# A change to a kernel

A Trainium2 kernel in Tile. Each change is traced through the code before it is run; then its result is given, and at the end why.

## The inputs

From the reference program:

~~~python
D_MODEL = 1024
BATCH = 1
SEQ = 256
DEPTH = 1
EPS = 1e-6
NEG = -1e30
SGU_WIDTH = 1024
SGU_GROUPS = 8
SGU_GROUP_DIM = SGU_WIDTH // SGU_GROUPS
CHUNK = 128
ATT_HEADS = 8
ATT_HEAD_DIM = 128
ATT_WIDTH = ATT_HEADS * ATT_HEAD_DIM
MOBA_BLOCK = 256
MOBA_TOPK = 3
Q_BLOCK = 64
NUM_BUCKETS = 32
MAX_DISTANCE = 128
IN_WIDTH = 2 * SGU_WIDTH + 3 * ATT_WIDTH
N_BRANCH = 2
MEM_LEN = 256
X_HEADS = 4
X_HEAD_DIM = 128
X_WIDTH = X_HEADS * X_HEAD_DIM
N_GROUPS = 8
EXPERTS_PER_GROUP = 8
N_EXPERTS = N_GROUPS * EXPERTS_PER_GROUP
TOP_K_EXPERTS = 2
EXPERT_HIDDEN = 512
MOE_BLOCK = 256
kernel_name = 'hybrid_sgu_moba_hmoe_block'
_drawn_inputs = setup_inputs
def setup_inputs(seed: int = 0) -> dict:
    key = jax.random.key(seed)
    ks = jax.random.split(key, 32)
    f32 = jnp.float32
    L = DEPTH
    D = D_MODEL
    def nrm(k, shape, scale):
        return jax.random.normal(k, shape, f32) * scale
    return {
        'x': nrm(ks[0], (BATCH, SEQ, D), 1.0),
        'mem': nrm(ks[1], (BATCH, MEM_LEN, D), 1.0),
        'norm_mix': 1.0 + nrm(ks[2], (L, D), 0.1),
        'w_in': nrm(ks[3], (L, D, IN_WIDTH), D ** -0.5),
        'w_gate': nrm(ks[4], (L, D, N_BRANCH * D), D ** -0.5),
        'b_gate': nrm(ks[5], (L, N_BRANCH * D), 0.1),
        'sgu_norm': 1.0 + nrm(ks[6], (L, SGU_WIDTH), 0.1),
        'w_spatial': nrm(ks[7], (L, SGU_GROUPS, CHUNK, CHUNK), CHUNK ** -0.5),
        'b_spatial': 1.0 + nrm(ks[8], (L, SGU_GROUPS, CHUNK), 0.1),
        'w_branch_a': nrm(ks[9], (L, SGU_WIDTH, D), SGU_WIDTH ** -0.5),
        'w_branch_b': nrm(ks[10], (L, ATT_WIDTH, D), ATT_WIDTH ** -0.5),
        'rel_bias': nrm(ks[11], (NUM_BUCKETS, ATT_HEADS), 0.3),
        'w_o': nrm(ks[12], (L, D, D), D ** -0.5),
        'norm_x': 1.0 + nrm(ks[13], (L, D), 0.1),
        'norm_mem': 1.0 + nrm(ks[14], (L, D), 0.1),
        'w_xq': nrm(ks[15], (L, D, X_WIDTH), D ** -0.5),
        'w_xkv': nrm(ks[16], (L, D, 2 * X_WIDTH), D ** -0.5),
        'w_xo': nrm(ks[17], (L, X_WIDTH, D), X_WIDTH ** -0.5),
        'norm_ffn': 1.0 + nrm(ks[18], (L, D), 0.1),
        'w_router_group': nrm(ks[19], (L, D, N_GROUPS), D ** -0.5),
        'b_router_group': nrm(ks[20], (L, N_GROUPS), 0.01),
        'w_router_expert': nrm(ks[21], (L, D, N_EXPERTS), D ** -0.5),
        'b_router_expert': nrm(ks[22], (L, N_EXPERTS), 0.01),
        'w_e_gate': nrm(ks[23], (L, N_EXPERTS, D, EXPERT_HIDDEN), D ** -0.5),
        'w_e_up': nrm(ks[24], (L, N_EXPERTS, D, EXPERT_HIDDEN), D ** -0.5),
        'w_e_down': nrm(ks[25], (L, N_EXPERTS, EXPERT_HIDDEN, D), EXPERT_HIDDEN ** -0.5),
        'norm_final': 1.0 + nrm(ks[26], (D,), 0.1),
    }
def setup_inputs(seed=0):
    import zlib
    import numpy as np
    out = dict(_drawn_inputs(seed))
    spreads = {}
    factors = {'norm_x': 3.729, 'b_router_group': 12.647, 'b_router_expert': 7.508}
    for name, (base, spread) in spreads.items():
        noise = np.random.default_rng([zlib.crc32(name.encode()), seed]).standard_normal(out[name].shape)
        drawn = base * np.exp(spread * noise) if base else spread * noise
        out[name] = jnp.asarray(drawn.astype(out[name].dtype))
    for name, factor in factors.items():
        out[name] = (out[name] * factor).astype(out[name].dtype)
    return out
~~~

## The kernel

This version passes the check below. Parts that the changes do not touch are left out, as marked.

~~~python
import math
from contextlib import ExitStack
import numpy as np
import concourse.bass as bass
import concourse.tile as tile
from concourse import mybir
from concourse.masks import make_identity
from concourse._compat import with_exitstack
F32 = mybir.dt.float32
F32R = mybir.dt.float32r
BF16 = mybir.dt.bfloat16
I32 = mybir.dt.int32
AF = mybir.ActivationFunctionType
ALU = mybir.AluOpType
AX = mybir.AxisListType
PSUM = bass.MemoryType.PSUM
DRAM = bass.MemoryType.DRAM
P = 128
D = 1024
T = 256
KC = D // P
EPS = 1e-6
NEG = -1e30
NE, NG, EPG = 64, 8, 8
EH = 512
SLOTS = 32
GE = 4
NGRP = NE // GE
HEADS, XHEADS = 8, 4
NBIG = 20
NBIG2 = 3
WARM0, WARM = 11, 16
CAPS = (9, 12, 14, 15, 13)
SPLIT_BUFS, SPLIT_K = 3, 4
MAGIC = float(0x5F3759DF)
PACKED = [("v", 4), ("u", 4), ("wa", 4), ("g", 8), ("k", 4), ("q", 4), ("va", 4), ("wb", 4), ("wo", 4),
          ("xk", 2), ("xq", 2), ("xv", 2), ("xo", 2)]
def _dense_index(name, i):
    base = 0
    for n, c in PACKED:
        if n == name:
            return base + i
        base += c
ORDER = [(n, i) for n, c in (("v", 4), ("u", 4), ("g", 8), ("va", 4)) for i in range(c)]
# ... lines 45 to 48 left out
def block_kernel(ctx, tc, x, xt, mem, memt, wp, par, wrp, brt, wsp, bsp, rel, oneh, gfin, weg, weu, wed, out):
    nc = tc.nc
    V, S, G, PE = nc.vector, nc.scalar, nc.gpsimd, nc.tensor
    const = ctx.enter_context(tc.tile_pool(name="const", bufs=1))
    big = ctx.enter_context(tc.tile_pool(name="big", bufs=NBIG))
    dram = ctx.enter_context(tc.tile_pool(name="dram", bufs=1, space=DRAM))
    live = {"w": 0, "a": 0, "x": 0}
    made = [0]
    extra = []
    def slot(name, shape=(P, 2048), dtype=F32, kind="a"):
        live[kind] += 1
        made[0] += 1
        assert live["w"] + live["a"] <= NBIG, (name, live)
        pool = extra[0] if kind == "x" else big
        return pool.tile(list(shape), dtype, tag="big", name=f"{name}_{made[0]}")
    def drop(n=1, kind="a"):
        live[kind] -= n
    pieces = [(wp[_dense_index(name, i)], (P, 2048)) for name, i in ORDER]
    def up_pieces(w, g, h):
        ws = w[g * GE:(g + 1) * GE].rearrange("e (p k) n -> p e k n", p=P)[:, :, 4 * h:4 * h + 4, :]
        if g == 0 and h == 0 and w is weg:
            return [(ws[:, :, k], (P, GE, EH)) for k in range(4)]
        return [(ws[:, e], (P, 4, EH)) for e in range(GE)]
    def down_pieces(g):
        ws = wed[g * GE:(g + 1) * GE].rearrange("e (j p) n -> p e j n", p=P)
        if g + 1 < NGRP:
            return [(ws[:, e, 2 * h:2 * h + 2], (P, 2, D)) for h in range(2) for e in range(GE)]
        halves = [(ws[:, e, 2 * h:2 * h + 2, n * 512:(n + 1) * 512], (P, 2, 512))
                  for n in range(2) for h in range(2 - n) for e in range(GE)]
        return halves + [(ws[:, e, j, 512:], (P, 512)) for j in (2, 3) for e in range(GE)]
    for g in range(NGRP):
        for h in range(2):
            pieces += up_pieces(weg, g, h) + up_pieces(weu, g, h)
        pieces += down_pieces(g)
    loaded = {}
    nxt, used, cap = [0], [0], [6]
    def pump():
        while nxt[0] < len(pieces):
            if extra and live["x"] < NBIG2:
                kind = "x"
            elif live["w"] < cap[0] and live["w"] + live["a"] < NBIG:
                kind = "w"
            else:
                break
            src, shape = pieces[nxt[0]]
            t = slot("w", shape, kind=kind)
            nc.sync.dma_start(t, src)
            loaded[nxt[0]] = (t, kind)
            nxt[0] += 1
    taken = []
    def take():
        i = used[0]
        used[0] += 1
        t, kind = loaded.pop(i)
        taken.append(kind)
        return t
    def done():
        while taken:
            live[taken.pop()] -= 1
        pump()
    h = const.tile([P, 2, D], F32, name="h")
    prm = const.tile([P, 56], F32, name="prm")
    nc.sync.dma_start(prm, par)
    g_mix, g_x, g_mem, g_sgu, g_ffn, b_gate = (
        prm[:, 0:8], prm[:, 8:16], prm[:, 16:24], prm[:, 24:32], prm[:, 32:40], prm[:, 40:56])
    xT = slot("xT", (P, KC, T))
    for c in range(4):
        if c % 2 == 0:
            loaded[c // 2] = (slot("w", kind="w"), "w")
        cs = slice(c % 2 * 1024, c % 2 * 1024 + 1024)
        nc.sync.dma_start(xT[:, 2 * c:2 * c + 2], xt[:, 2 * c:2 * c + 2])
        nc.sync.dma_start(loaded[c // 2][0][:, cs], pieces[c // 2][0][:, cs])
    nxt[0] = 2
    cap[0] = 3
    pump()
    nc.sync.dma_start(h, x.rearrange("(t p) d -> p t d", p=P))
    cap[0] = 6
    pump()
    ident = const.tile([P, P], F32, name="ident")
    make_identity(nc, ident)
    ss4, ss3 = const.tile([P, 2, 2], F32, name="ss4"), const.tile([P, 2], F32, name="ss3")
    lg = const.tile([P, 2, 72], F32, name="lg")
    brB = const.tile([P, 72], F32, name="brB")
    warm = const.tile([P, 1], F32, name="warm")
    S.activation(warm, ident[:, 0:1], AF.Gelu_apprx_tanh)
    def keep_warm(ps, n):
        for _ in range(n):
            PE.matmul(ps[:, :P], ident, ident, start=True, stop=True)
    def rsqrt_of(pool, ss, n, name, rest=None):
        w = ss.shape[1]
        m = pool.tile([P, w], F32, tag="rs_m", name="rs_m", bufs=2)
        m3 = pool.tile([P, w], F32, tag="rs_3", name="rs_3", bufs=2)
        t = pool.tile([P, w], F32, tag="rs_t", name="rs_t", bufs=2)
        u = pool.tile([P, w], F32, tag="rs_u", name="rs_u", bufs=2)
        y = pool.tile([P, w], F32, tag=name, name=name, bufs=1)
        if rest is None:
            V.tensor_scalar(m, ss, 1.0 / n, EPS, op0=ALU.mult, op1=ALU.add)
        else:
            V.scalar_tensor_tensor(m, ss, 1.0 / n, rest, op0=ALU.mult, op1=ALU.add)
        V.tensor_scalar(y.bitcast(I32), m.bitcast(I32), -0.5, MAGIC, op0=ALU.mult, op1=ALU.add)
        V.tensor_scalar(m3, m, -27.0 / 1024.0, None, op0=ALU.mult)
        def squared(by):
            for c in range(w):
                cs = slice(c, c + 1)
                V.scalar_tensor_tensor(t[:, cs], y[:, cs], y[:, cs], by[:, cs], op0=ALU.mult, op1=ALU.mult)
        squared(m)
        V.scalar_tensor_tensor(u, t, -10.0 / 3.0, t, op0=ALU.add, op1=ALU.mult)
        V.scalar_tensor_tensor(y, u, 5.0, y, op0=ALU.add, op1=ALU.mult)
        squared(m3)
        V.scalar_tensor_tensor(y, t, 0.5625, y, op0=ALU.add, op1=ALU.mult)
        return y
    with ExitStack() as ph:
        spl = ph.enter_context(tc.tile_pool(name="spl", bufs=SPLIT_BUFS))
        sm = ph.enter_context(tc.tile_pool(name="sm", bufs=2))
        acc = ph.enter_context(tc.tile_pool(name="acc", bufs=4, space=PSUM))
        tpp = ph.enter_context(tc.tile_pool(name="tpp", bufs=2, space=PSUM))
        atp = ph.enter_context(tc.tile_pool(name="atp", bufs=2, space=PSUM))
        def one(name, shape, dtype=F32):
            return sm.tile(list(shape), dtype, tag=name, name=name, bufs=1)
        newest = [None, None]
        def after_split():
            both = ExitStack()
            for ins in newest:
                both.enter_context(tc.issue_after(ins.ins))
            return both
        def split(src, shape):
            hi = spl.tile(shape, F32R, tag="hi", name="hi")
            lo = spl.tile(shape, F32R, tag="lo", name="lo")
            newest[0] = S.activation(hi, src, AF.Copy)
            newest[1] = V.tensor_sub(lo, src, hi.bitcast(F32))
            return hi, lo
        def parts(hi, lo, src, scale=None):
            if scale is None:
                a = S.activation(hi, src, AF.Copy)
                v = V.tensor_sub(lo, src, hi.bitcast(F32))
            else:
                a = S.activation(hi, src, AF.Copy, scale=scale)
                v = V.scalar_tensor_tensor(lo, src, scale, hi.bitcast(F32), op0=ALU.mult, op1=ALU.subtract)
            return a, v
        def to_features(xs, gam, hi, lo):
            for kp in range(KC // 2):
                tp = tpp.tile([P, 2, T], F32, tag="tp", name="tp")
                for j in range(2):
                    k = 2 * kp + j
                    for t in range(2):
                        PE.transpose(tp[:, j, t * P:(t + 1) * P], xs[:, t, k * P:(k + 1) * P], ident)
                for j in range(2):
                    k = 2 * kp + j
                    parts(hi[:, k], lo[:, k], tp[:, j], gam[:, k:k + 1])
        def mx_tile(name):
            return sm.tile([P, 2, T], F32, tag="mx", name=name, bufs=3)
        def squares(src, ss):
            junk = mx_tile("junk")
            S.activation(junk.rearrange("p a b -> p (a b)").bitcast(BF16), src, AF.Square, accum_out=ss)
        def row_of(r, name):
            rp = tpp.tile([P, T], F32, tag="tp", name="rp")
            for t in range(2):
                PE.matmul(rp[:, t * P:(t + 1) * P], r[:, t:t + 1].to_broadcast([P, P]), ident, start=True, stop=True)
            row = sm.tile([P, T], F32, tag="row", name=name, bufs=1)
            S.activation(row, rp, AF.Copy)
            return row[:, None, :].to_broadcast([P, 2, T])
        def feature_out(c, xh, xl, evac):
            w = take().rearrange("p (k n) -> p k n", k=KC)
            ps = acc.tile([P, 2, T], F32, tag="acc", name="acc")
            for m in range(2):
                for k0 in range(0, KC, 2 * SPLIT_K):
                    wh, wl = split(w[:, k0:k0 + 2 * SPLIT_K, m * P:(m + 1) * P], [P, 2 * SPLIT_K, P])
                    for k in range(k0, k0 + 2 * SPLIT_K):
                        PE.matmul(ps[:, m], wh[:, k - k0], xh[:, k], start=(k == 0), stop=False)
                        PE.matmul(ps[:, m], wh[:, k - k0], xl[:, k], start=False, stop=False)
                        PE.matmul(ps[:, m], wl[:, k - k0], xh[:, k], start=False, stop=(k == KC - 1))
            done()
            evac(c, ps)
        def token_out(c, kpieces, xh, xl, evac, before=None):
            ps = [acc.tile([P, 512], F32, tag="acc", name="acc") for _ in range(2)]
# ... lines 224 to 241 left out
        if WARM0:
            keep_warm(acc.tile([P, 512], F32, tag="acc", name="idle"), WARM0)
        xh, xl = slot("xh", (P, KC, T), F32R), slot("xl", (P, KC, T), F32R)
        rows = {}
        def x_parts(k0, k1):
            for k in range(k0, k1):
                rows["last"] = parts(xh[:, k], xl[:, k], xT[:, k], g_mix[:, k:k + 1])
# ... lines 249 to 254 left out
        G.affine_select(wspt, wspt, pattern=[[0, 8], [1, P]], compare_op=ALU.is_ge, fill=0.0, base=0,
                        channel_multiplier=-1)
        vg = slot("vg", (P, 2, D))
        ssv = one("ssv", [P, 2])
        def v_evac(c, t, ps):
            S.activation(vg[:, t, c * 512:(c + 1) * 512], ps, AF.Gelu_apprx_tanh, scale=rows["x"][:, t:t + 1])
        def input_rms():
            ssx = one("ssx", [P, 2])
            for t in range(2):
                squares(h[:, t], ssx[:, t:t + 1])
            rows["x"] = rsqrt_of(sm, ssx, D, "rx")
            rows["xB"] = row_of(rows["x"], "rxB")
# ... lines 267 to 270 left out
        def between(k):
            if k == 4:
                with after_split():
                    input_rms()
                    for t in range(2):
                        v_evac(0, t, ps0[t])
# ... lines 277 to 284 left out
        def u_evac(c, ps):
            t = mx_tile("ut")
            V.tensor_tensor(t, ps, rxB, op=ALU.mult)
            S.activation(uT[:, 2 * c:2 * c + 2], t, AF.Gelu_apprx_tanh)
# ... lines 289 to 291 left out
        oht = sm.tile([P, 384], F32, tag="s", name="oht", bufs=4)[:32]
        nc.sync.dma_start(relt, rel)
        nc.sync.dma_start(oht, oneh)
        bp = atp.tile([HEADS, 384], F32, tag="at", name="bp")
        PE.matmul(bp, relt, oht, start=True, stop=True)
        bs = sm.tile([P, 384], F32, tag="s", name="bs", bufs=4)[:HEADS]
        V.tensor_copy(bs[:, :256], bp[:, :256])
        V.memset(bs[:, 256:], NEG)
        brow = dram.tile([HEADS, 384], F32, name="brow")
        skew = dram.tile([HEADS, P, 384], F32, name="skew")
        bias = slot("bias", (P, HEADS, 256))
        nc.sync.dma_start(brow, bs)
        nc.sync.dma_start(skew, bass.AP(tensor=brow.tensor, offset=brow.offset, ap=[[384, HEADS], [0, P], [1, 384]]))
        nc.sync.dma_start(bias, bass.AP(tensor=skew.tensor, offset=skew.offset + 127,
                                        ap=[[383, P], [P * 384, HEADS], [1, 256]]))
        gates = [slot("g0", (P, KC, T)), slot("g1", (P, KC, T))]
        def gate_evac(c, ps):
            t = mx_tile("gt")
            V.tensor_tensor(t, ps, rxB, op=ALU.mult)
            for m in range(2):
                k = 2 * c + m
                S.activation(gates[k // 8][:, k % 8], t[:, m], AF.Sigmoid, bias=b_gate[:, k:k + 1])
        uh, ul = slot("uh", (P, KC, T), F32R), slot("ul", (P, KC, T), F32R)
        def sgu_mix(gp):
            mp = atp.tile([P, 2, T], F32, tag="at", name="mp")
# ... lines 317 to 333 left out
        def va_evac(c, t, ps):
            S.activation(va[:, t, c * 512:(c + 1) * 512], ps, AF.Copy, scale=rx[:, t:t + 1])
# ... lines 336 to 339 left out
        def k_evac(c, ps):
            V.tensor_tensor(kT[:, 2 * c:2 * c + 2], ps, rxB, op=ALU.mult)
        def q_evac(c, ps):
            V.tensor_tensor(qT[:, 2 * c:2 * c + 2], ps, rxB, op=ALU.mult)
# ... lines 344 to 346 left out
        def scores(hd):
            sp = atp.tile([P, 384], F32, tag="at", name="sp")
            PE.matmul(sp[:, :256], qT[:, hd, P:], kT[:, hd, :], start=True, stop=True)
            PE.matmul(sp[:, 256:], qT[:, hd, :P], kT[:, hd, :P], start=True, stop=True)
            s = sm.tile([P, 384], F32, tag="s", name="s", bufs=4)
            V.scalar_tensor_tensor(s[:, :256], sp[:, :256], sc, bias[:, hd], op0=ALU.mult, op1=ALU.add)
            V.scalar_tensor_tensor(s[:, 256:], sp[:, 256:], sc, bias[:, hd, P:], op0=ALU.mult, op1=ALU.add)
            nm = sm.tile([P, 2], F32, tag="nm", name="nm")
            V.tensor_reduce(nm[:, 0:1], s[:, :256], axis=AX.X, op=ALU.max, negate=True)
            V.tensor_reduce(nm[:, 1:2], s[:, 256:], axis=AX.X, op=ALU.max, negate=True)
            su = sm.tile([P, 2], F32, tag="su", name="su")
            S.activation(s[:, :256], s[:, :256], AF.Exp, bias=nm[:, 0:1], accum_out=su[:, 0:1])
            S.activation(s[:, 256:], s[:, 256:], AF.Exp, bias=nm[:, 1:2], accum_out=su[:, 1:2])
            ri = sm.tile([P, 2], F32, tag="ri", name="ri")
# ... lines 361 to 364 left out
        def mix_values(hd):
            s = probs.pop(hd)
            pt = tpp.tile([P, 384], F32, tag="tp", name="pt")
            PE.transpose(pt[:, :P], s[:, 256:], ident)
            PE.transpose(pt[:, P:256], s[:, :P], ident)
            PE.transpose(pt[:, 256:], s[:, P:256], ident)
            pT = sm.tile([P, 384], F32, tag="s", name="pT", bufs=4)
            S.activation(pT, pt, AF.Copy)
            op = atp.tile([P, T], F32, tag="at", name="op")
            PE.matmul(op, va[:, 0, hd * P:(hd + 1) * P], pT[:, :256], start=True, stop=False)
            PE.matmul(op[:, P:], va[:, 1, hd * P:(hd + 1) * P], pT[:, 256:], start=False, stop=True)
            parts(ah[:, hd], al[:, hd], op)
        def ya_evac(c, ps):
            cs = slice(2 * c, 2 * c + 2)
            V.tensor_mul(gates[0][:, cs], gates[0][:, cs], ps)
# ... lines 380 to 401 left out
        def merge(c, ps):
            cs = slice(2 * c, 2 * c + 2)
            t = mx_tile("mt")
            V.tensor_mul(t, ps, gates[1][:, cs])
            V.tensor_add(t, t, gates[0][:, cs])
            parts(mh[:, cs], ml[:, cs], t)
# ... lines 408 to 410 left out
        def add_h(c, t, ps):
            V.tensor_add(h[:, t, c * 512:(c + 1) * 512], h[:, t, c * 512:(c + 1) * 512], ps)
# ... lines 413 to 429 left out
        def kx_evac(c, ps):
            V.tensor_tensor(kxT[:, 2 * c:2 * c + 2], ps, rmB, op=ALU.mult)
# ... lines 432 to 441 left out
        V.tensor_scalar(rys, ry, sc, None, op0=ALU.mult)
        qx = slot("qx")[:, :1024].rearrange("p (h t) -> p h t", h=XHEADS)
        wr = []
        for n in range(2):
            half = sm.tile([P, 384], F32, tag="s", name="wr", bufs=4)[:, :4 * 72].rearrange("p (k n) -> p k n", k=4)
# ... lines 447 to 450 left out
        def xscores(hd):
            sp = atp.tile([P, 2, T], F32, tag="at", name="xsp")
            for t in range(2):
                PE.matmul(sp[:, t], qx[:, hd, t * P:(t + 1) * P], kxT[:, hd], start=True, stop=True)
            nm = sm.tile([P, 2], F32, tag="nm", name="xnm")
# ... lines 456 to 458 left out
            su = sm.tile([P, 2], F32, tag="su", name="xsu")
# ... lines 460 to 462 left out
            ri = sm.tile([P, 2], F32, tag="ri", name="xri")
# ... lines 464 to 476 left out
        for hd in range(XHEADS):
            pr = probs.pop(hd)
            pt = tpp.tile([P, 2, T], F32, tag="tp", name="xpt")
# ... lines 480 to 484 left out
            op = atp.tile([P, T], F32, tag="at", name="xop")
# ... lines 486 to 489 left out
        lps = [atp.tile([P, 72], F32, tag="at", name="lp") for _ in range(2)]
        def h3_squares(n):
            for t in range(2):
                junk = acc.tile([P, 512], F32, tag="acc", name="junk3")
                S.activation(junk, h[:, t, n * 512:(n + 1) * 512], AF.Square, accum_out=ss4[:, t, n:n + 1])
        def turn(kp):
            tp = tpp.tile([P, 2, T], F32, tag="tp", name="tp3")
            turned[kp] = mx_tile("x3T")
            for j in range(2):
                k = 2 * kp + j
                for t in range(2):
                    PE.transpose(tp[:, j, t * P:(t + 1) * P], h[:, t, k * P:(k + 1) * P], ident)
                if j == 0:
                    V.tensor_scalar(turned[kp][:, j], tp[:, j], g_ffn[:, k:k + 1], None, op0=ALU.mult)
                else:
                    S.activation(turned[kp][:, j], tp[:, j], AF.Copy, scale=g_ffn[:, k:k + 1])
        turned = {}
        def logits(kp):
            for j in range(2):
                k = 2 * kp + j
                for t in range(2):
                    mm = PE.matmul(lps[t], turned[kp][:, j, t * P:(t + 1) * P], wr[k],
                                   start=(k == 0), stop=(k == KC - 1))
            return mm
        def between(k):
            if k:
                turn(0)
                turn(1)
                h3_squares(0)
                V.tensor_scalar(ss3, ss4[:, :, 0], 1.0 / D, EPS, op0=ALU.mult, op1=ALU.add)
# ... lines 520 to 529 left out
        mm = logits(3)
        for t in range(2):
            V.scalar_tensor_tensor(lg[:, t], lps[t], r3[:, t:t + 1], brB, op0=ALU.mult, op1=ALU.add)
        if WARM:
            with tc.issue_after(mm.ins):
                keep_warm(acc.tile([P, 512], F32, tag="acc", name="idle"), WARM)
    extra.append(ctx.enter_context(tc.tile_pool(name="big2", bufs=NBIG2)))
    mo = ctx.enter_context(tc.tile_pool(name="mo", bufs=1))
    ps_g = ctx.enter_context(tc.tile_pool(name="ps_g", bufs=1, space=PSUM))
    ps_u = ctx.enter_context(tc.tile_pool(name="ps_u", bufs=1, space=PSUM))
    ps_a = ctx.enter_context(tc.tile_pool(name="ps_a", bufs=1, space=PSUM))
    ps_t = ctx.enter_context(tc.tile_pool(name="ps_t", bufs=2, space=PSUM))
    def mt(name, shape, dtype=F32, bufs=1):
        return mo.tile(list(shape), dtype, tag=name, name=name, bufs=bufs)
    pump()
    iom = mt("iom", [P, 2, 8])
    G.iota(iom, pattern=[[0, 2], [-1, 8]], base=8, channel_multiplier=0, allow_small_or_imprecise_dtypes=True)
    low = mt("low", [P, 8, 8])
    G.memset(low, 1.0)
    G.affine_select(low, low, pattern=[[1, 8], [-1, 8]], compare_op=ALU.is_gt, fill=0.0, base=0, channel_multiplier=0)
    ios = mt("ios", [P, SLOTS])
    G.iota(ios, pattern=[[1, SLOTS]], base=1, channel_multiplier=0, allow_small_or_imprecise_dtypes=True)
    io128 = mt("io128", [P, P])
    G.iota(io128, pattern=[[1, P]], base=1, channel_multiplier=0, allow_small_or_imprecise_dtypes=True)
    io64 = mt("io64", [P, NE])
    G.iota(io64, pattern=[[-1, NE]], base=NE, channel_multiplier=0, allow_small_or_imprecise_dtypes=True)
    tri = mt("tri", [P, 2, P], BF16)
    G.memset(tri, 1.0)
# ... lines 558 to 560 left out
    def bc8(a):
        return a.to_broadcast([P, 2, 8])
    gm = mt("gm", [P, 2, 1])
    V.tensor_reduce(gm, gl, axis=AX.X, op=ALU.max)
    gc = mt("gc", [P, 2, 8])
    V.tensor_tensor(gc, gl, bc8(gm), op=ALU.is_ge)
    V.tensor_mul(gc, gc, iom)
    gb = mt("gb", [P, 2, 1])
    V.tensor_reduce(gb, gc, axis=AX.X, op=ALU.max)
    og = mt("og", [P, 2, 8])
    V.tensor_tensor(og, gc, bc8(gb), op=ALU.is_equal)
# ... lines 572 to 575 left out
    V.tensor_tensor(ev, el.rearrange("p t (g j) -> p t g j", g=8), og[:, :, :, None].to_broadcast(sq8), op=ALU.mult)
    V.tensor_reduce(es, ev.rearrange("p t g j -> p t j g"), axis=AX.X, op=ALU.add)
    mine, other = es[:, :, :, None].to_broadcast(sq8), es[:, :, None, :].to_broadcast(sq8)
    V.tensor_tensor(ev, other, mine, op=ALU.is_equal)
    V.tensor_tensor(ev2[:, :, :, 1], other, mine, op=ALU.is_gt)
    V.tensor_tensor(ev, ev, low[:, None, :, :].to_broadcast(sq8), op=ALU.mult)
    V.tensor_reduce(ahead, ev2.rearrange("p t j a i -> p t j (a i)"), axis=AX.X, op=ALU.add)
    wt = mt("wt", [P, 2, NE])
    ab = mt("ab", [P, 2, NE], BF16)
# ... lines 585 to 587 left out
    rp = ps_u.tile([P, 3, NE], F32, tag="u", name="rp")
    PE.matmul(rp[:, 0], tri[:, 1], ab[:, 0], start=True, stop=True)
    PE.matmul(rp[:, 1], tri[:, 0], ab[:, 0], start=True, stop=False)
    PE.matmul(rp[:, 1], tri[:, 1], ab[:, 1], start=False, stop=True)
    PE.matmul(rp[:, 2], tri[:, 0], ab[:, 0], start=True, stop=False)
    PE.matmul(rp[:, 2], tri[:, 0], ab[:, 1], start=False, stop=True)
    rk = mt("rk", [P, 2, NE])
    def pick(g):
        gt = mt("gt", [P, 2, P])
        for t in range(2):
            x = rk[:, t, g * GE:(g + 1) * GE]
            V.tensor_tensor(gt[:, t].rearrange("p (e s) -> p e s", e=GE), x[:, :, None].to_broadcast([P, GE, SLOTS]),
                            ios[:, None, :].to_broadcast([P, GE, SLOTS]), op=ALU.is_equal)
        return gt
    for es_ in (slice(0, GE), slice(GE, NE)):
        V.scalar_tensor_tensor(rk[:, :, es_], rp[:, 0:2, es_], 1.0, ab[:, :, es_], op0=ALU.add, op1=ALU.mult)
        if es_.start == 0:
            gt = pick(0)
    g3b = g_ffn[:, :, None].to_broadcast([P, KC, P])
    def gather_chunks(xg, gt, k0, size):
        ks = slice(k0, k0 + size)
        xp = ps_t.tile([P, size, P], F32, tag="t", name="xp")
        for k in range(size):
            for t in range(2):
                PE.matmul(xp[:, k], h[:, t, (k0 + k) * P:(k0 + k + 1) * P], gt[:, t], start=(t == 0), stop=(t == 1))
        V.tensor_tensor(xg[:, ks], xp, g3b[:, ks], op=ALU.mult)
    def gather(gt):
        xg = mt("xg", [P, KC, P])
        for k0 in (0, 4):
            gather_chunks(xg, gt, k0, 4)
        return xg
    def by_slot(gt, gw):
        cp = ps_t.tile([P, T + 1], F32, tag="t", name="cp")
        for t in range(2):
            PE.transpose(cp[:, t * P:(t + 1) * P], gw[:, t], ident)
        for t in range(2):
            PE.matmul(cp[:, T:], gt[:, t], r3[:, t:t + 1], start=(t == 0), stop=(t == 1))
        cw = mt("cw", [P, T + 1], bufs=2)
        S.activation(cw, cp, AF.Copy)
        return cw
    def weigh(g, gt):
        gw = mt("gw", [P, 2, P])
        for t in range(2):
            w = wt[:, t, g * GE:(g + 1) * GE]
            G.tensor_tensor(gw[:, t].rearrange("p (e s) -> p e s", e=GE),
                            gt[:, t].rearrange("p (e s) -> p e s", e=GE),
                            w[:, :, None].to_broadcast([P, GE, SLOTS]), op=ALU.mult)
        return by_slot(gt, gw)
    silu = [None]
    def hidden(ws, pg, pu, cw):
        sg, hd, hT = ws[:, 0:512], ws[:, 512:1024], ws[:, 1024:1536].rearrange("p (j n) -> p j n", j=4)
        silu[0] = S.activation(sg, pg, AF.Silu, scale=cw[:, T:])
        V.scalar_tensor_tensor(hd, pu, cw[:, T:], sg, op0=ALU.mult, op1=ALU.mult)
        hp = ps_t.tile([P, 4, P], F32, tag="t", name="hp")
        for j in range(4):
            PE.transpose(hp[:, j], hd[:, j * P:(j + 1) * P], ident)
        S.activation(hT, hp, AF.Copy)
        return hT
    y_acc = [[ps_a.tile([P, 512], F32, tag=f"a{t}{n}", name=f"a{t}{n}") for n in range(2)] for t in range(2)]
    def combine(ws, py, cw, n, first=False, last=True):
        ns = slice(n * 512, (n + 1) * 512)
        S.activation(ws[:, ns], py[n], AF.Copy)
        for t in range(2):
            mm = PE.matmul(y_acc[t][n], cw[:, t * P:(t + 1) * P], ws[:, ns], start=first, stop=last)
        return mm
    xg = mt("xg", [P, KC, P])
    for k0 in (0, 2):
        gather_chunks(xg, gt, k0, 2)
    ge = mt("ge", [P, 2, 8])
    gz = mt("gz", [P, 2, 1])
    V.tensor_tensor(ge, gl, bc8(gm), op=ALU.subtract)
    S.activation(ge, ge, AF.Exp)
    V.tensor_reduce(gz, ge, axis=AX.X, op=ALU.add)
    m1, t8 = mt("m1", [P, 2, 1]), mt("t8", [P, 2, 8])
    V.tensor_reduce(m1, es, axis=AX.X, op=ALU.max)
    V.tensor_tensor(t8, es, bc8(m1), op=ALU.subtract)
    S.activation(t8, t8, AF.Exp)
    V.scalar_tensor_tensor(t8, ahead, 1.5, t8, op0=ALU.is_lt, op1=ALU.mult)
    w1 = mt("w1", [P, 2, 1])
    V.tensor_reduce(w1, t8, axis=AX.X, op=ALU.add)
    V.tensor_mul(w1, w1, gz)
    V.reciprocal(w1, w1)
    V.tensor_mul(t8, t8, bc8(w1))
    V.tensor_tensor(wt.rearrange("p t (g j) -> p t g j", g=8), og[:, :, :, None].to_broadcast(sq8),
                    t8[:, :, None, :].to_broadcast(sq8), op=ALU.mult)
    jobs = mt("jobs", [P, NE])
    job2 = mt("job2", [P, NE])
    V.tensor_scalar(jobs, rp[:, 2], float(SLOTS), None, op0=ALU.is_gt)
    V.tensor_scalar(job2, rp[:, 2], float(SLOTS + P), None, op0=ALU.is_gt)
    V.tensor_add(jobs, jobs, job2)
    njf = mt("njf", [P, 1])
    V.tensor_reduce(njf, jobs, axis=AX.X, op=ALU.add)
    nji = mt("nji", [P, 1], I32)
    V.tensor_copy(nji, njf)
    ssf = mt("ssf", [P, 2, 2])
    sf, root = mt("sf", [P, 2]), mt("root", [P, 2])
    eps = mt("eps", [P, 1])
    eps_root = mt("eps_root", [P, 1])
    G.memset(eps, EPS)
    def finish(t, n):
        ns = slice(n * 512, (n + 1) * 512)
        hp = h[:, t].rearrange("q (k p) -> q p k", k=KC)[:, n * 64:(n + 1) * 64, :]
        V.tensor_tensor(hn[:, t, ns].rearrange("q (p k) -> q p k", k=KC), hp,
                        y_acc[t][n].rearrange("q (p k) -> q p k", k=KC), op=ALU.add)
        if t == 0:
            S.activation(fo[:, t, ns], hn[:, t, ns], AF.Square, accum_out=ssf[:, t, n:n + 1])
        else:
            V.scalar_tensor_tensor(fo[:, t, ns], hn[:, t, ns], 1.0, hn[:, t, ns], op0=ALU.mult, op1=ALU.mult,
                                   accum_out=ssf[:, t, n:n + 1])
        G.tensor_mul(hg[:, t, ns], hn[:, t, ns], gf[:, ns])
    def finish_root():
        V.tensor_add(sf, ssf[:, :, 0], ssf[:, :, 1])
        S.activation(root, sf, AF.Sqrt, scale=1.0 / D, bias=eps)
    gps = []
    for g in range(NGRP):
        final = g + 1 == NGRP
        cap[0] = NBIG - (1 if g + 4 < NGRP else 5)
        if g + 4 == NGRP:
            gfr = slot("gf")
        if g + 3 == NGRP:
            nc.sync.dma_start(gfr[0:1, D:], gfin)
        if g + 2 == NGRP:
            gf = gfr[:, :D]
            V.memset(gf[0:1, :P], 1.0)
            for n in range(2):
                gp = ps_t.tile([P, 512], F32, tag="t", name="gp")
                PE.matmul(gp, gf[0:1, :P], gfr[0:1, D + n * 512:D + (n + 1) * 512], start=True, stop=True)
                gps.append(gp)
            for n in range(2):
                S.activation(gf[:, n * 512:(n + 1) * 512], gps[n], AF.Copy)
        pg = ps_g.tile([P, EH], F32, tag="g", name="pg")
        pu = ps_u.tile([P, EH], F32, tag="u", name="pu")
        for hh in range(2):
            for po_ in (pg, pu):
                by_chunk = g == 0 and hh == 0 and po_ is pg
                wg = [] if by_chunk else [take() for _ in range(GE)]
                for k in range(4):
                    if by_chunk:
                        wk = take()
                    for e in range(GE):
                        es_ = slice(SLOTS * e, SLOTS * (e + 1))
                        PE.matmul(po_[es_], xg[:, 4 * hh + k, es_], wk[:, e] if by_chunk else wg[e][:, k],
                                  start=(hh == 0 and k == 0), stop=(hh == 1 and k == 3))
                    if by_chunk:
                        done()
                        if k in (1, 3):
                            gather_chunks(xg, gt, k + 3, 2)
                if not by_chunk:
                    done()
        if g == 0:
            cw = weigh(0, gt)
        ws = slot("ws")
        hT = hidden(ws, pg, pu, cw)
        cw_now = cw
        if not final:
            gt = pick(g + 1)
            xg, cw = gather(gt), weigh(g + 1, gt)
        else:
            fo, hg, hn = slot("fo", (P, 2, D)), slot("hg", (P, 2, D)), slot("hn", (P, 2, D))
        py = [ps_t.tile([P, 512], F32, tag="t", name="py") for _ in range(2)]
        def down(j, n, wd):
            for e in range(GE):
                es_ = slice(SLOTS * e, SLOTS * (e + 1))
                PE.matmul(py[n][es_], hT[:, j, es_], wd[e], start=(j == 0), stop=(j == 3))
        if not final:
            for hh in range(2):
                wd = [take() for _ in range(GE)]
                for j in range(2):
                    for n in range(2):
                        down(2 * hh + j, n, [w[:, j, n * 512:(n + 1) * 512] for w in wd])
                done()
            for n in range(2):
                combine(ws, py, cw_now, n, g == 0, False)
        else:
            for hh in range(2):
                wd = [take() for _ in range(GE)]
                for j in range(2):
                    down(2 * hh + j, 0, [w[:, j] for w in wd])
                done()
            mm = combine(ws, py, cw_now, 0)
            for t in range(2):
                finish(t, 0)
            with tc.issue_after(silu[0].ins):
                S.activation(eps_root, eps, AF.Sqrt)
            with tc.issue_after(mm.ins):
                wd = [take() for _ in range(GE)]
                for j in range(2):
                    down(j, 1, [w[:, j] for w in wd])
                done()
                for j in range(2, 4):
                    down(j, 1, [take() for _ in range(GE)])
                done()
                combine(ws, py, cw_now, 1)
                for t in range(2):
                    finish(t, 1)
            finish_root()
        drop()
        pump()
    nj = nc.values_load(nji[0:1, 0:1], min_val=0, max_val=16)
    with tc.If(nj > 0):
        with tc.For_i(0, nj, 1):
            e64 = mt("ev2", [P, 2, 8, 2, 8]).rearrange("p a b c d -> p (a b c d)")
            c64, o64, t64 = (e64[:, i * NE:(i + 1) * NE] for i in range(3))
            V.tensor_scalar(c64, jobs, 0.0, None, op0=ALU.is_gt)
            V.tensor_mul(c64, c64, io64)
            b64 = mt("b64", [P, 1])
            V.tensor_reduce(b64, c64, axis=AX.X, op=ALU.max)
            V.tensor_scalar(o64, c64, b64, None, op0=ALU.is_equal)
            base = mt("base", [P, 1])
            V.tensor_mul(t64, o64, jobs)
            V.tensor_reduce(base, t64, axis=AX.X, op=ALU.add)
            V.tensor_scalar(base, base, float(P), float(SLOTS - P), op0=ALU.mult, op1=ALU.add)
            V.tensor_sub(jobs, jobs, o64)
            eif, eii = mt("eif", [P, 1]), mt("eii", [P, 1], I32)
            V.tensor_scalar(eif, b64, -1.0, float(NE), op0=ALU.mult, op1=ALU.add)
            V.tensor_copy(eii, eif)
            ei = nc.values_load(eii[0:1, 0:1], engines=(mybir.EngineType.SP,), min_val=0, max_val=NE - 1)
            gt, gw = mt("gt", [P, 2, P]), mt("gw", [P, 2, P])
            re_, we_ = mt("re", [P, 2]), mt("we", [P, 2])
            for t in range(2):
                V.tensor_mul(t64, rk[:, t], o64)
                V.tensor_reduce(re_[:, t:t + 1], t64, axis=AX.X, op=ALU.add)
                V.tensor_sub(re_[:, t:t + 1], re_[:, t:t + 1], base)
                V.tensor_mul(t64, wt[:, t], o64)
                V.tensor_reduce(we_[:, t:t + 1], t64, axis=AX.X, op=ALU.add)
                V.tensor_scalar(gt[:, t], io128, re_[:, t:t + 1], None, op0=ALU.is_equal)
                V.tensor_scalar(gw[:, t], io128, re_[:, t:t + 1], we_[:, t:t + 1], op0=ALU.is_equal, op1=ALU.mult)
            xg, cw = gather(gt), by_slot(gt, gw)
            pg = ps_g.tile([P, EH], F32, tag="g", name="pgo")
            pu = ps_u.tile([P, EH], F32, tag="u", name="puo")
            for hh in range(2):
                for po_, w in ((pg, weg), (pu, weu)):
                    wo = big.tile([P, 4, EH], F32, tag="big", name="wo")
                    nc.sync.dma_start(
                        wo, w[bass.ds(ei, 1)].rearrange("o (p k) n -> p (o k) n", p=P)[:, 4 * hh:4 * hh + 4, :])
                    for k in range(4):
                        PE.matmul(po_, xg[:, 4 * hh + k], wo[:, k], start=(hh == 0 and k == 0),
                                  stop=(hh == 1 and k == 3))
            ws = big.tile([P, 2048], F32, tag="big", name="wso")
            hT = hidden(ws, pg, pu, cw)
            py = [ps_t.tile([P, 512], F32, tag="t", name="pyo") for _ in range(2)]
            for hh in range(2):
                wo = big.tile([P, 2, D], F32, tag="big", name="wdo")
                nc.sync.dma_start(
                    wo, wed[bass.ds(ei, 1)].rearrange("o (j p) n -> p (o j) n", p=P)[:, 2 * hh:2 * hh + 2, :])
                for j in range(2):
                    for n in range(2):
                        PE.matmul(py[n], hT[:, 2 * hh + j], wo[:, j, n * 512:(n + 1) * 512],
                                  start=(hh == 0 and j == 0), stop=(hh == 1 and j == 1))
            for n in range(2):
                combine(ws, py, cw, n)
        for t in range(2):
            for n in range(2):
                finish(t, n)
        finish_root()
    rf, sq = mt("rf", [P, 2]), mt("sq", [P, 2])
    V.tensor_scalar(sf, sf, -0.5 / D, -0.5 * EPS, op0=ALU.mult, op1=ALU.add)
    V.reciprocal(rf, root)
    for t in range(2):
        ts = slice(t, t + 1)
        V.scalar_tensor_tensor(sq[:, ts], rf[:, ts], rf[:, ts], sf[:, ts], op0=ALU.mult, op1=ALU.mult)
    for t in range(2):
        ts = slice(t, t + 1)
        V.scalar_tensor_tensor(rf[:, ts], sq[:, ts], 1.5, rf[:, ts], op0=ALU.add, op1=ALU.mult)
    ov = out.rearrange("(t p) d -> p t d", p=P)
    for n in range(2):
        ns = slice(n * 512, (n + 1) * 512)
        V.tensor_scalar(fo[:, 0, ns], hg[:, 0, ns], rf[:, 0:1], None, op0=ALU.mult)
        S.activation(fo[:, 1, ns], hg[:, 1, ns], AF.Copy, scale=rf[:, 1:2])
        nc.sync.dma_start(ov[:, 0, ns], fo[:, 0, ns])
        nc.scalar.dma_start(ov[:, 1, ns], fo[:, 1, ns])
def _by_feature(w):
    return w.reshape(8, P, -1, 256).transpose(2, 1, 0, 3).reshape(-1, P, 2048)
def _by_token(w):
    return w.reshape(w.shape[0] // 512, 4, P, -1, 512).transpose(3, 0, 2, 1, 4).reshape(-1, P, 2048)
def _rows_down(a):
    return a.T.reshape(8, P, T).transpose(1, 0, 2)
def _distance_buckets():
    dist = 255 - np.arange(384)
    n = np.maximum(dist, 0)
    nf = np.maximum(n, 1).astype(np.float32)
    large = 16 + (np.log(nf / np.float32(16)) / np.float32(math.log(128 / 16)) * np.float32(16)).astype(np.int32)
    bucket = np.where(n < 16, n, np.minimum(large, 31))
    return ((np.arange(32)[:, None] == bucket) & (dist >= 0)).astype(np.float32)
def _arrays(x, mem, norm_mix, w_in, w_gate, b_gate, sgu_norm, w_spatial, b_spatial, w_branch_a, w_branch_b,
            rel_bias, w_o, norm_x, norm_mem, w_xq, w_xkv, w_xo, norm_ffn, w_router_group, b_router_group,
# ... lines 874 to 886 left out
    wr = wr[perm].reshape(8, P, 72).transpose(1, 0, 2)
    return {
        "x": x[0][:, perm], "xt": _rows_down(x[0]), "mem": mem[0], "memt": _rows_down(mem[0]), "wp": np.concatenate(dense), "par": par, "wrp": wr,
        "brt": np.concatenate([b_router_group[0], b_router_expert[0]])[None],
# ... lines 891 to 894 left out
def kernel(**inputs):
    import concourse.bacc as _bacc
    from concourse.bass_utils import run_bass_kernel_spmd as _run
    nc = _bacc.Bacc("TRN2", target_bir_lowering=False, num_devices=1)
    arrays, args = {}, []
    for name, a in _arrays(**{k: np.asarray(v) for k, v in inputs.items()}).items():
        a = np.ascontiguousarray(a)
        arrays[f"in_{name}"] = a
        args.append(nc.dram_tensor(f"in_{name}", a.shape, mybir.dt.from_np(a.dtype), kind="ExternalInput").ap())
    args.append(nc.dram_tensor("out_0", (T, D), F32, kind="ExternalOutput").ap())
    with tile.TileContext(nc) as tc:
        block_kernel(tc, *args)
    r = _run(nc, [arrays], core_ids=[0])
    return r.results[0]["out_0"].reshape(1, T, D)
~~~

## The check

Each version is built for the chip and then run in the instruction-level simulator with its race detector on. The run must end, and the outputs must be finite and agree with the reference within bounds. A version can fail by a data race, a semaphore race, a deadlock, NaN or inf, wrong values, a read of memory that it has not written, or a refusal by the build. The simulator fills memory that was never written with NaN and refuses most reads of bytes that still belong to an earlier tile. Tile gives a tile its slot at its first write; tiles of one tag take their slots in the order in which the code first writes them, while other ready work may be reordered; a deadlock over slots is found when the kernel is built.

## Change 1, to the kernel above

~~~diff
--- before.py
+++ after.py
@@ -32,6 +32,8 @@
 WARM0, WARM = 11, 16
 CAPS = (9, 12, 14, 15, 13)
 SPLIT_BUFS, SPLIT_K = 3, 4
+BLOCKS = [(0, 512), (512, 768), (768, 1024)]
+WARM_END = 3
 MAGIC = float(0x5F3759DF)
 PACKED = [("v", 4), ("u", 4), ("wa", 4), ("g", 8), ("k", 4), ("q", 4), ("va", 4), ("wb", 4), ("wo", 4),
           ("xk", 2), ("xq", 2), ("xv", 2), ("xo", 2)]
@@ -71,11 +73,8 @@
         return [(ws[:, e], (P, 4, EH)) for e in range(GE)]
     def down_pieces(g):
         ws = wed[g * GE:(g + 1) * GE].rearrange("e (j p) n -> p e j n", p=P)
-        if g + 1 < NGRP:
-            return [(ws[:, e, 2 * h:2 * h + 2], (P, 2, D)) for h in range(2) for e in range(GE)]
-        halves = [(ws[:, e, 2 * h:2 * h + 2, n * 512:(n + 1) * 512], (P, 2, 512))
-                  for n in range(2) for h in range(2 - n) for e in range(GE)]
-        return halves + [(ws[:, e, j, 512:], (P, 512)) for j in (2, 3) for e in range(GE)]
+        return [(ws[:, e, 2 * h:2 * h + 2, lo:hi], (P, 2, hi - lo))
+                for lo, hi in (BLOCKS if g + 1 == NGRP else [(0, D)]) for h in range(2) for e in range(GE)]
     for g in range(NGRP):
         for h in range(2):
             pieces += up_pieces(weg, g, h) + up_pieces(weu, g, h)
@@ -644,12 +643,12 @@
         S.activation(hT, hp, AF.Copy)
         return hT
     y_acc = [[ps_a.tile([P, 512], F32, tag=f"a{t}{n}", name=f"a{t}{n}") for n in range(2)] for t in range(2)]
-    def combine(ws, py, cw, n, first=False, last=True):
-        ns = slice(n * 512, (n + 1) * 512)
-        S.activation(ws[:, ns], py[n], AF.Copy)
-        for t in range(2):
-            mm = PE.matmul(y_acc[t][n], cw[:, t * P:(t + 1) * P], ws[:, ns], start=first, stop=last)
-        return mm
+    def sums(t, lo, hi):
+        return y_acc[t][lo // 512][:, lo % 512:lo % 512 + hi - lo]
+    def combine(ws, py, dst, cw, lo, hi, first=False, last=False):
+        S.activation(ws[:, lo:hi], py, AF.Copy)
+        for t in range(2):
+            PE.matmul(dst[t], cw[:, t * P:(t + 1) * P], ws[:, lo:hi], start=first, stop=last)
     xg = mt("xg", [P, KC, P])
     for k0 in (0, 2):
         gather_chunks(xg, gt, k0, 2)
@@ -679,25 +678,34 @@
     V.tensor_reduce(njf, jobs, axis=AX.X, op=ALU.add)
     nji = mt("nji", [P, 1], I32)
     V.tensor_copy(nji, njf)
-    ssf = mt("ssf", [P, 2, 2])
-    sf, root = mt("sf", [P, 2]), mt("root", [P, 2])
-    eps = mt("eps", [P, 1])
-    eps_root = mt("eps_root", [P, 1])
+    ssf = mt("ssf", [P, 2, len(BLOCKS)])
+    mean, half = mt("mean", [P, 2]), mt("half", [P, 2])
+    eps, root = mt("eps", [P, 1]), mt("root", [P, 2])
+    rf, sq = mt("rf", [P, 2]), mt("sq", [P, 2])
     G.memset(eps, EPS)
-    def finish(t, n):
-        ns = slice(n * 512, (n + 1) * 512)
-        hp = h[:, t].rearrange("q (k p) -> q p k", k=KC)[:, n * 64:(n + 1) * 64, :]
-        V.tensor_tensor(hn[:, t, ns].rearrange("q (p k) -> q p k", k=KC), hp,
-                        y_acc[t][n].rearrange("q (p k) -> q p k", k=KC), op=ALU.add)
-        if t == 0:
-            S.activation(fo[:, t, ns], hn[:, t, ns], AF.Square, accum_out=ssf[:, t, n:n + 1])
+    ov = out.rearrange("(t p) d -> p t d", p=P)
+    def squares_of(t, b, src):
+        lo, hi = BLOCKS[b]
+        S.activation(hn[:, t, lo:hi], src, AF.Square, accum_out=ssf[:, t, b:b + 1])
+        ts = slice(t, t + 1)
+        if b + 1 < len(BLOCKS):
+            V.tensor_scalar(mean[:, ts], ssf[:, t, b:b + 1], 1.0 / D, mean[:, ts] if b else EPS, op0=ALU.mult, op1=ALU.add)
         else:
-            V.scalar_tensor_tensor(fo[:, t, ns], hn[:, t, ns], 1.0, hn[:, t, ns], op0=ALU.mult, op1=ALU.mult,
-                                   accum_out=ssf[:, t, n:n + 1])
-        G.tensor_mul(hg[:, t, ns], hn[:, t, ns], gf[:, ns])
-    def finish_root():
-        V.tensor_add(sf, ssf[:, :, 0], ssf[:, :, 1])
-        S.activation(root, sf, AF.Sqrt, scale=1.0 / D, bias=eps)
+            S.activation(root[:, ts], ssf[:, t, b:b + 1], AF.Sqrt, scale=1.0 / D, bias=mean[:, ts])
+            V.scalar_tensor_tensor(half[:, ts], ssf[:, t, b:b + 1], 1.0 / D, mean[:, ts], op0=ALU.mult, op1=ALU.add)
+            V.tensor_scalar(half[:, ts], half[:, ts], -0.5, None, op0=ALU.mult)
+    def weighted(t, b, src):
+        lo, hi = BLOCKS[b]
+        V.tensor_mul(hg[:, t, lo:hi], src, gf[:, lo:hi])
+    def norm(t):
+        ts = slice(t, t + 1)
+        V.reciprocal(rf[:, ts], root[:, ts])
+        V.scalar_tensor_tensor(sq[:, ts], rf[:, ts], rf[:, ts], half[:, ts], op0=ALU.mult, op1=ALU.mult)
+        V.scalar_tensor_tensor(rf[:, ts], sq[:, ts], 1.5, rf[:, ts], op0=ALU.add, op1=ALU.mult)
+        S.activation(fo[:, t, :512], hg[:, t, :512], AF.Copy, scale=rf[:, ts])
+        V.tensor_scalar(fo[:, t, 512:], hg[:, t, 512:], rf[:, ts], None, op0=ALU.mult)
+        nc.scalar.dma_start(ov[:, t, :512], fo[:, t, :512])
+        nc.sync.dma_start(ov[:, t, 512:], fo[:, t, 512:])
     gps = []
     for g in range(NGRP):
         final = g + 1 == NGRP
@@ -744,47 +752,73 @@
             xg, cw = gather(gt), weigh(g + 1, gt)
         else:
             fo, hg, hn = slot("fo", (P, 2, D)), slot("hg", (P, 2, D)), slot("hn", (P, 2, D))
-        py = [ps_t.tile([P, 512], F32, tag="t", name="py") for _ in range(2)]
-        def down(j, n, wd):
-            for e in range(GE):
-                es_ = slice(SLOTS * e, SLOTS * (e + 1))
-                PE.matmul(py[n][es_], hT[:, j, es_], wd[e], start=(j == 0), stop=(j == 3))
+        def down(j, py, e, wd):
+            es_ = slice(SLOTS * e, SLOTS * (e + 1))
+            return PE.matmul(py[es_], hT[:, j, es_], wd, start=(j == 0), stop=(j == 3))
         if not final:
+            py = [ps_t.tile([P, 512], F32, tag="t", name="py") for _ in range(2)]
             for hh in range(2):
                 wd = [take() for _ in range(GE)]
                 for j in range(2):
                     for n in range(2):
-                        down(2 * hh + j, n, [w[:, j, n * 512:(n + 1) * 512] for w in wd])
+                        for e in range(GE):
+                            down(2 * hh + j, py[n], e, wd[e][:, j, n * 512:(n + 1) * 512])
                 done()
             for n in range(2):
-                combine(ws, py, cw_now, n, g == 0, False)
+                combine(ws, py[n], [y_acc[t][n] for t in range(2)], cw_now, n * 512, (n + 1) * 512, g == 0)
+            if g == 0:
+                for t in range(2):
+                    for n in range(2):
+                        hv = h[:, t].rearrange("q (k p) -> q p k", k=KC)[:, n * 64:(n + 1) * 64, :]
+                        PE.matmul(y_acc[t][n].rearrange("q (p k) -> q p k", k=KC), ident, hv, start=False, stop=False)
         else:
-            for hh in range(2):
-                wd = [take() for _ in range(GE)]
-                for j in range(2):
-                    down(2 * hh + j, 0, [w[:, j] for w in wd])
-                done()
-            mm = combine(ws, py, cw_now, 0)
-            for t in range(2):
-                finish(t, 0)
             with tc.issue_after(silu[0].ins):
-                S.activation(eps_root, eps, AF.Sqrt)
-            with tc.issue_after(mm.ins):
-                wd = [take() for _ in range(GE)]
-                for j in range(2):
-                    down(j, 1, [w[:, j] for w in wd])
-                done()
-                for j in range(2, 4):
-                    down(j, 1, [take() for _ in range(GE)])
-                done()
-                combine(ws, py, cw_now, 1)
+                S.activation(rf[:, 0:1], eps, AF.Sqrt)
+            totals = []
+            for b, (lo, hi) in enumerate(BLOCKS):
+                at_end = b + 1 == len(BLOCKS)
+                py = ps_t.tile([P, hi - lo], F32, tag="t", name="py")
+                dst = [sums(t, lo, hi) for t in range(2)]
+                if at_end:
+                    for t in range(2):
+                        V.tensor_copy(hn[:, t, lo:hi], dst[t])
+                    dst = [p.tile([P, hi - lo], F32, tag=n, name=f"end{t}") for t, (p, n) in
+                           enumerate(((ps_g, "g"), (ps_u, "u")))]
+                    for t in range(2):
+                        PE.matmul(dst[t], ident, hn[:, t, lo:hi], start=True, stop=False)
+                for hh in range(2):
+                    if at_end and hh:
+                        for e in range(GE):
+                            wd = take()
+                            for j in range(2):
+                                mm = down(2 + j, py, e, wd[:, j])
+                            if e + 1 < GE:
+                                with tc.issue_after(mm.ins):
+                                    keep_warm(idle, WARM_END)
+                    else:
+                        wd = [take() for _ in range(GE)]
+                        for j in range(2):
+                            for e in range(GE):
+                                mm = down(2 * hh + j, py, e, wd[e][:, j])
+                        if at_end:
+                            idle = ps_t.tile([P, P], F32, tag="t", name="idle")
+                            with tc.issue_after(mm.ins):
+                                keep_warm(idle, WARM_END)
+                    done()
+                combine(ws, py, dst, cw_now, lo, hi, last=True)
+                totals.append(dst)
                 for t in range(2):
-                    finish(t, 1)
-            finish_root()
+                    squares_of(t, b, dst[t])
+                    weighted(t, b, dst[t])
+                    if at_end:
+                        norm(t)
         drop()
         pump()
     nj = nc.values_load(nji[0:1, 0:1], min_val=0, max_val=16)
     with tc.If(nj > 0):
+        for t in range(2):
+            for b, (lo, hi) in enumerate(BLOCKS):
+                V.tensor_copy(hn[:, t, lo:hi], totals[b][t])
         with tc.For_i(0, nj, 1):
             e64 = mt("ev2", [P, 2, 8, 2, 8]).rearrange("p a b c d -> p (a b c d)")
             c64, o64, t64 = (e64[:, i * NE:(i + 1) * NE] for i in range(3))
@@ -835,27 +869,19 @@
                         PE.matmul(py[n], hT[:, 2 * hh + j], wo[:, j, n * 512:(n + 1) * 512],
                                   start=(hh == 0 and j == 0), stop=(hh == 1 and j == 1))
             for n in range(2):
-                combine(ws, py, cw, n)
-        for t in range(2):
+                S.activation(ws[:, n * 512:(n + 1) * 512], py[n], AF.Copy)
             for n in range(2):
-                finish(t, n)
-        finish_root()
-    rf, sq = mt("rf", [P, 2]), mt("sq", [P, 2])
-    V.tensor_scalar(sf, sf, -0.5 / D, -0.5 * EPS, op0=ALU.mult, op1=ALU.add)
-    V.reciprocal(rf, root)
-    for t in range(2):
-        ts = slice(t, t + 1)
-        V.scalar_tensor_tensor(sq[:, ts], rf[:, ts], rf[:, ts], sf[:, ts], op0=ALU.mult, op1=ALU.mult)
-    for t in range(2):
-        ts = slice(t, t + 1)
-        V.scalar_tensor_tensor(rf[:, ts], sq[:, ts], 1.5, rf[:, ts], op0=ALU.add, op1=ALU.mult)
-    ov = out.rearrange("(t p) d -> p t d", p=P)
-    for n in range(2):
-        ns = slice(n * 512, (n + 1) * 512)
-        V.tensor_scalar(fo[:, 0, ns], hg[:, 0, ns], rf[:, 0:1], None, op0=ALU.mult)
-        S.activation(fo[:, 1, ns], hg[:, 1, ns], AF.Copy, scale=rf[:, 1:2])
-        nc.sync.dma_start(ov[:, 0, ns], fo[:, 0, ns])
-        nc.scalar.dma_start(ov[:, 1, ns], fo[:, 1, ns])
+                ns = slice(n * 512, (n + 1) * 512)
+                for t in range(2):
+                    pt = ps_t.tile([P, 512], F32, tag="t", name="pt")
+                    PE.matmul(pt, cw[:, t * P:(t + 1) * P], ws[:, ns], start=True, stop=True)
+                    V.tensor_add(hn[:, t, ns], hn[:, t, ns], pt)
+        for t in range(2):
+            for b, (lo, hi) in enumerate(BLOCKS):
+                weighted(t, b, hn[:, t, lo:hi])
+                squares_of(t, b, hn[:, t, lo:hi])
+        for t in range(2):
+            norm(t)
 def _by_feature(w):
     return w.reshape(8, P, -1, 256).transpose(2, 1, 0, 3).reshape(-1, P, 2048)
 def _by_token(w):
~~~

### Trace

1. Hunks in order.
 - Constants `BLOCKS`, `WARM_END`.
 - `down_pieces`: the last group becomes 3 blocks × 2 halves × 4 experts = 24 pieces of (P, 2, 512) or (P, 2, 256), tag `big`.
 - `sums` and a new `combine` with an explicit destination.
 - Small tiles `mean`, `half`, `rf`, `sq` replace `sf`, `eps_root` and the later `rf`, `sq`; `squares_of`, `weighted`, `norm` replace `finish` and `finish_root`.
 - Group loop: at g = 0 `h` is added into `y_acc` by identity matmuls. The final group runs three blocks, the last summing into tags `g` and `u`, with `idle` on tag `t`.
 - Overflow path: `hn` is filled from `totals`, `pt` tiles are added on VectorE, and the epilogue repeats inside the `If`.

2. Do taken pieces match loaded ones? The list runs over (lo, hi), then h, then e. The consumer runs over b, hh, then four `take()` calls. For b=0, `wd[e][:, j]` is [P, 512]. For b=1 and b=2 it is [P, 256], matching `py` of width hi - lo. In the last half, each `take()` gives one expert and `wd[:, j]` is used for j = 0, 1 as `down(2 + j, ...)`. All 24 are consumed; `done()` clears four at a time.

3. Slots of `big`. In the final group the "a" tiles are `gfr`, `ws`, `fo`, `hg`, `hn`: five. `cap[0] = NBIG - 5` is 15, so 20 at most, which equals `NBIG`. Pumping continues in `done()`, so a piece is always loaded before its `take()`.

4. PSUM count: `ps_g` 1, `ps_u` 1, `ps_a` 4, `ps_t` 2, eight banks as before. Tag `t` in the final group is first written in the order `hp`, py0, py1, py2, `idle`. With two slots, py2 needs py0 evacuated and `idle` needs py1 evacuated. Each evacuation is `S.activation(ws[:, lo:hi], py, AF.Copy)` of a block already complete in code, and that copy waits for no later tile of the tag. So `keep_warm(idle, WARM_END)` waits on nothing behind itself. `issue_after(mm.ins)` points backward on the same engine. No cycle forms.

5. Accumulation into `y_acc`. At g = 0 `combine(..., g == 0)` sets start for each whole 512-column bank, setting the written-bits on all columns. The added `PE.matmul(y_acc..., ident, hv, start=False, stop=False)` then adds. Shapes: `hv` is h with (k p) viewed as p, k, rows n*64 to n*64+64, giving [P, 64, 8]; the output view is also [P, 64, 8], 512 columns, one bank. Column order p*8+k is the order the removed `finish` used. Both matmul operands are SBUF fp32; identity times h gives h. The addition happens once.

6. Does block 2 lose or double anything? `sums(t, 768, 1024)` is `y_acc[t][1][:, 256:512]`, holding h plus groups 0 to 14. It is copied into `hn[:, t, 768:1024]`, and an identity matmul with start=True puts it in `end0`/`end1`, setting the bits on those 256 columns. `combine` with start False adds group 15. Blocks 0 and 1 add group 15 in `y_acc` directly. Each column gets every group once.

7. Is reading columns 256:512 without a stop there a fault? The Trainium skill's PSUM page says a synchronised read of a partial sum mid-group is allowed by hardware, and that `last_mm` has no observable effect. The copy follows the PE writers of that tile by a tracked dependency.

8. Bank conflicts: ScalarE squares and VectorE `weighted` both read `dst[t]`; reads against reads in one bank do collide by the same skill page. Each pair is on one tile, where Tile serializes two engines on the same bank. The block 2 copy shares bank `y_acc[t][1]` with the block 1 readers and the block 1 matmul, again one tile. `idle` and py2 are separate tiles, hence separate banks.

9. `down` with e outside j: py rows 32e to 32e+32 are one quadrant each. Quadrant e starts at j=0 in half 0 and stops at j=3. A start by expert 1 clears only its own quadrant, so swapping the loops is harmless.

10. `combine` writes `ws[:, lo:hi]` below 1024, while `hT` is `ws[:, 1024:1536]`. Later blocks' matmuls still find `hT` intact.

11. Who writes `hn`? Block 0 and 1 squares use it as a dump. Block 2 writes the copy, PE reads it, then the Square overwrites 768:1024: a tracked write after read. Nothing reads the dump later; in the `If`, every block is refilled by `V.tensor_copy(hn[:, t, lo:hi], totals[b][t])`.

12. Arithmetic. b=0: mean = ss0/D + EPS. b=1: mean = ss1/D + mean. b=2: root = sqrt(ss2/D + mean), and half = -0.5 of the same sum. `norm`: y = 1/root, sq = y·y·half, rf = (sq + 1.5)·y, the old Newton step. A float beside a [P, 1] scalar in `tensor_scalar` fits the engine's immediate-or-pointer operands. `rf[:, 0:1]` first takes the table-warming Sqrt of `eps`, whose memset precedes it; `V.reciprocal` then overwrites it.

13. `weighted` has one PSUM input and the SBUF `gf`, legal on VectorE. GpSimd, which cannot reach PSUM, no longer takes part there. Its `hg` covers 0:1024 over three blocks before `norm(t)` reads it.

14. Output written twice: does anything order the first store and the store in the `If`? The second `norm` rewrites `fo`, which must wait for the first DMA's read, signalled by its completion; the second DMA then waits for that write. The Trainium skill's DMA page states the full increment means the data has landed. Both halves keep their chain.

15. Overflow loop: both `py` tiles are copied into `ws` before the first `pt`, so tag `t` is free. `pt` is start and stop, then added to `hn` with one PSUM input. After the loop `weighted` reads `hn` before the in-place Square. `pgo` reuses tag `g` only after the `totals` copy of `end0`, which stands earlier in the `If`.

16. Small tiles in `mo`: seven before, seven after; SBUF does not grow. The omitted lines in `_arrays` are not touched.

17. No fault was found. The riskiest new access is the block 2 hand-over into `end0`/`end1`; there `PE.matmul(dst[t], ident, hn[:, t, lo:hi], start=True, stop=False)` sets fresh bits before `combine` adds. A remaining doubt is the release of tags `g` and `u` inside the `If`. The forecast is that the version passes.

Verdict before the run: it passes the check (chance of passing: 83 in 100).

### Result

The version deadlocked.

~~~text
DeadlockException: Deadlock detected!
Tile pgo_6816 (needed by I-6733, BassTileLoopBlock from kernel.py::822) is waiting for a slot of tag 'g' of pool 'ps_g' (bufs=1); all of that tag's slots are held by end0_6652.
If the tiles on a line above must be live at the same time, raise bufs= for their tag or give some of them another tag.
  line 931, in kernel: with tile.TileContext(nc) as tc:
~~~

## Trying a fix

`pgo_6816`, needed by loop block I-6733 at line 822, waits for tag `g`, whose single slot `end0_6652` holds; line 931 is the context whose exit schedules. `end0` is `totals[2][0]`, and the change reads it inside the `If` through `V.tensor_copy(hn[:, t, lo:hi], totals[b][t])`. The tile comes from outside and the `If` is one scheduled unit, so the release evidently cannot come between that copy and the nested loop; step 15 trusted text order. `end1` and `puo` repeat this on tag `u`. The tiles in `y_acc` have tags of their own. All eight PSUM banks are taken, so another buffer would not fit. The repair ends both tiles' use before the `If`: block 2 is copied into `hn` there, after its Square dump.

~~~diff
--- before.py
+++ after.py
@@ -815,8 +815,10 @@
         drop()
         pump()
+    for t in range(2):
+        V.tensor_copy(hn[:, t, BLOCKS[-1][0]:], totals[-1][t])
     nj = nc.values_load(nji[0:1, 0:1], min_val=0, max_val=16)
     with tc.If(nj > 0):
         for t in range(2):
-            for b, (lo, hi) in enumerate(BLOCKS):
+            for b, (lo, hi) in enumerate(BLOCKS[:-1]):
                 V.tensor_copy(hn[:, t, lo:hi], totals[b][t])
         with tc.For_i(0, nj, 1):
~~~

Every use of `end0` and `end1` now precedes the `If`, so tags `g` and `u` are free for `pgo` and `puo`, as in the passing kernel. The copies follow the Square that dumps into the same columns, and block 2's sums stay in `hn` for the overflow path. No tile or byte is added. The remaining risk is a fault hidden behind the deadlock, mainly in the second output store or the overflow additions; a pass is likely. Chance of passing: 86 in 100.

The patched version passed the check.

The pass, obtained without a run on a chip, confirms that ending both tiles' use before the `If` removes the cycle; it does not show where a release inside the `If` would stand. The patch cures the fault. It gives up leaving block 2's two copies to the overflow path: they now always run. Opening the end tiles at [P, EH] and letting the loop sum into them is an untested alternative.

## Why change 1 failed

The rule that decides the case is that a tile's release depends on all its accessors, while an `If` is scheduled as one discrete unit. With `bufs=1`, a tile made outside and read inside still holds its slot when the nested loop asks for it.

In the kernel before the change, all uses of the group loop's `pg` and `pu` ended before the `If`. The PSUM tiles from outside that were read inside it were those of `y_acc`, whose tags no other tile shares.

On a chip. The build stops while the instructions are being ordered, so no program exists and nothing reaches a chip.

On a chip. The build stops while the instructions are being ordered, so no program exists and nothing reaches a chip.

The trace in hindsight. Step 15 went wrong: "`pgo` reuses tag `g` only after the `totals` copy of `end0`, which stands earlier in the `If`". It never asked where the release of a tile made outside the `If` can stand, nor whether the loop asks for its slots as one block.

The printed code gave the warning: `bufs=1` on `ps_g` and `ps_u`, `totals` crossing into `with tc.If`, and `pgo` and `puo` on the same tags in the loop. In the patched version the tiles of `totals` that are still read inside are those of `y_acc`.

Step 4 followed tag `t` for cycles but not `g` and `u`, which carry `end0` and `end1`; its "No cycle forms" holds for tag `t` alone. Step 17 named "the release of tags `g` and `u` inside the `If`" as a doubt and then forecast a pass without following it.

To carry over. When a change lets a conditional block read or write a tile made before it, check whether a loop inside that block first writes another tile of the same tag, and whether `bufs` allows both to hold slots. A last access placed earlier in the same block does not show that the slot is free for the loop.
